# Two-layer recurrent and attention block with dense and mixture-of-experts feed-forward

A Trainium2 kernel in raw Bass, and a series of changes to it. Each change is traced through the code, then its result is given.

The kernel holds 256 tokens as two tiles in `xs` and runs two layers: a recurrent and attention mixer in each, then a dense feed-forward in layer 0 and routed experts in layer 1. SP streams weight units into a ring of seven slots; ACT and DVE split every half unit into `w_hi` and `w_lo`, and PE forms each of their products from three matmuls. ACT also applies the table functions and takes sums of squares, DVE does masking, subtraction and normalisation, and Pool turns the sums into `rstd`. The experts run in a loop of `extras + EXPERTS` items that gathers up to 128 tokens each and adds the results into `y_sum`. All engines are ordered only by hand-written counting semaphores, such as `half_done` for weight halves consumed and `comb_added` for writes of `y_sum`.

## The inputs

The reference program's inputs, by name, type and shape:

~~~text
x: float32 [1, 256, 1024]
positions: int32 [1, 256]
pre_mix_g: float32 [2, 1024]
w_in: float32 [2, 1024, 2560]
conv_w: float32 [2, 4, 512]
conv_b: float32 [2, 512]
w_rgate: float32 [2, 8, 64, 64]
b_rgate: float32 [2, 512]
w_igate: float32 [2, 8, 64, 64]
b_igate: float32 [2, 512]
lru_lambda: float32 [2, 512]
attn_out_g: float32 [2, 512]
lru_out_g: float32 [2, 512]
w_out: float32 [2, 1024, 1024]
post_mix_g: float32 [2, 1024]
pre_ffn_g: float32 [2, 1024]
post_ffn_g: float32 [2, 1024]
dense_w_gate: float32 [1, 1024, 3584]
dense_w_up: float32 [1, 1024, 3584]
dense_w_down: float32 [1, 3584, 1024]
router_w: float32 [1, 1024, 8]
moe_w_gate: float32 [1, 8, 1024, 3584]
moe_w_up: float32 [1, 8, 1024, 3584]
moe_w_down: float32 [1, 8, 3584, 1024]
~~~

## The kernel

This version passes the check below. Parts that the changes do not touch are left out, as marked.

~~~python
from contextlib import ExitStack
import math
import numpy as np
import concourse.bass as bass
from concourse import mybir
F32 = mybir.dt.float32
F32R = mybir.dt.float32r
I32 = mybir.dt.int32
ALU = mybir.AluOpType
ACT = mybir.ActivationFunctionType
AX_X = mybir.AxisListType.X
P = 128
T = 256
TT = T // P
D = 1024
DK = D // P
LAYERS = 2
HEADS, DH = 8, 64
AW = HEADS * DH
LW = 512
LJ = LW // P
ROT = DH // 4
HALF = ROT // 2
TAPS = 4
FF = 3584
EXPERTS = 8
EPS = 1e-6
NEG = -1e30
SCALE = 1.0 / math.sqrt(DH)
UCOLS = 2048
HCOLS = UCOLS // 2
RING = 7
AHEAD = 6
FC = UCOLS // DK
NCH = FF // FC
FPC = FC // P
EC = 512
ENC = FF // EC
ETC = EC // P
C = 128
NCHUNK = -(-T // C)
NCAND = (NCHUNK - 1) * EXPERTS
NEXTRA = (2 * T - 1) // C
NITEM = EXPERTS + NEXTRA
IN_ORDER = [6, 7, 8, 9, 0, 1, 2, 3, 4, 5]
OUT_ORDER = [2, 3, 0, 1]
def dense_units():
    order = [("gate", 0), ("up", 0)]
    for c in range(1, NCH):
        order += [("gate", c), ("up", c), ("down", c - 1)]
    return order + [("down", NCH - 1)]
def expert_units():
    def two(kind, c):
        return [(kind, c, 0), (kind, c, 1)]
    order = two("gate", 0) + two("up", 0)
    for c in range(1, ENC):
        order += two("gate", c) + two("up", c) + two("down", c - 1)
    return order + two("down", ENC - 1)
DENSE_UNITS = dense_units()
EXPERT_UNITS = expert_units()
NEU = len(EXPERT_UNITS)
PRE = []
# ... lines 63 to 67 left out
NPRE = len(PRE)
assert NEU % RING == 0 and (2 * NEU) % AHEAD == 0
PRE_AT = {u: n for n, u in enumerate(PRE)}
PARAM_COLS = [("conv_w", LAYERS * LJ * TAPS),
# ... lines 72 to 74 left out
CONST_COLS = [("ident", P), ("tri", P), ("iota", P), ("mask", T), ("inv_freq", HALF),
              ("first", EXPERTS), ("chunk0", NCAND), ("cand_e", NCAND), ("nth", NEXTRA)]
def columns(table):
    at, out = 0, {}
    for name, n in table:
        out[name] = (at, at + n)
        at += n
    return out, at
PAR, NPAR = columns(PARAM_COLS)
CON, NCON = columns(CONST_COLS)
# ... lines 85 to 87 left out
    def put(name, v):
        a, b = CON[name]
        c[:, a:b] = v
# ... lines 91 to 103 left out
PRE_MIX, ATTN, POST_MIX, PRE_FFN, POST_FFN = range(5)
def stat(layer, which, tt):
    return (layer * 5 + which) * TT + tt
def build(nc, x, positions, consts, params, gains, gate_blocks, in_units, out_units,
          dense_gate, dense_up, dense_down, moe_gate, moe_up, moe_down, out):
    with ExitStack() as ctx:
        def sb(name, shape, dt=F32):
            return ctx.enter_context(nc.sbuf_tensor(name, shape, dt))
        def sem(name):
            return ctx.enter_context(nc.semaphore(name))
# ... lines 114 to 162 left out
        def flat(t):
            return t[:, :, :].rearrange("p a b -> p (a b)")
# ... lines 165 to 180 left out
        psum = ctx.enter_context(nc.psum_tensor("psum", [P, 8, 512], F32))
        ps = [psum[:, i, :] for i in range(8)]
        NORM_BANKS = (0, 1, 6, 7)
        def cc(name, a=None, b=None):
            lo, hi = CON[name]
            return con[:, lo + (a or 0):(lo + b) if b is not None else hi]
        def pc(name, i):
            lo, _ = PAR[name]
            return par[:, lo + i:lo + i + 1]
# ... lines 190 to 276 left out
        def _(sync):
            sync.dma_start(xs[:, 0, :], x[0]).then_inc(x_loaded[0], 16)
            sync.dma_start(xs[:, 1, :], x[1]).then_inc(x_loaded[1], 16)
            sync.dma_start(gain[:, 0, :], gains[0:1].partition_broadcast(P)).then_inc(pre_gain_loaded, 16)
            sync.dma_start(con[:, :], consts).then_inc(consts_loaded, 16)
            sync.dma_start(par[:, :], params).then_inc(params_loaded, 16)
            source = {"gate": dense_gate, "up": dense_up, "down": dense_down}
            for n, (kind, layer, i) in enumerate(PRE):
                if n >= RING:
                    sync.wait_ge(lo_ready, 2 * (n - RING + 1))
                if kind == "in":
                    src = in_units[layer, IN_ORDER[i]]
                elif kind == "out":
                    src = out_units[layer, OUT_ORDER[i]]
                else:
                    src = source[kind][i]
                sync.dma_start(ring[:, n % RING, :], src).then_inc(unit_loaded[n % RING], 16)
            source_e = {"gate": moe_gate, "up": moe_up, "down": moe_down}
            def item_loads(item, expert, units=EXPERT_UNITS):
                for n, (kind, c, i) in enumerate(units):
                    sync.wait_ge(lo_ready, item * (2 * NEU) + 2 * (NPRE + n - RING + 1))
                    sync.dma_start(ring[:, (NPRE + n) % RING, :],
                                   source_e[kind][expert, 2 * c + i]).then_inc(unit_loaded[(NPRE + n) % RING], 16)
            with sync.Fori(0, EXPERTS) as item:
                item_loads(item, item)
            sync.wait_ge(routed, 1)
            extras = sync.value_load(extra_i[0:1, 0:1], min_val=0, max_val=NEXTRA)
            with sync.If(extras > 0):
                with sync.Fori(0, extras) as j:
                    expert = sync.value_load(extra_i[0:1, bass.ds(j + 1, 1)], min_val=0, max_val=EXPERTS - 1)
                    item_loads(j + EXPERTS, expert)
            item_loads(extras + EXPERTS, 0, EXPERT_UNITS[:AHEAD // 2])
            for tt in range(TT):
                sync.wait_ge(x_updated, TT * (2 * LAYERS - 1) + tt + 1)
                sync.dma_start(out[tt], xs[:, tt, :]).then_inc(stored, 16)
            sync.wait_ge(stored, 16 * TT)
        @block.gpsimd
        def _(pool):
            pool.memset(mhalf[:, :], -0.5).then_inc(pool_chain, 1)
            n = 1
            for layer in range(LAYERS):
                for which in (PRE_MIX, ATTN, POST_MIX, PRE_FFN, POST_FFN):
                    width = AW if which == ATTN else D
                    for tt in range(TT):
                        r = stat(layer, which, tt)
                        pool.wait_ge(sumsq_ready, r + 1)
                        pool.tensor_scalar(ms[:, r:r + 1], ssq[:, r:r + 1], 1.0 / width, EPS,
                                           ALU.mult, ALU.add).then_inc(pool_chain, 1)
                        n += 1
                        pool.wait_ge(pool_chain, n)
                        pool.tensor_tensor(rstd[:, r:r + 1], ms[:, r:r + 1], mhalf[:, :],
                                           ALU.pow).then_inc(rstd_ready, 1)
        @block.tensor
        def _(pe):
            def product(dst, stationary, moving, start, stop):
                s_hi, s_lo = stationary
                m_hi, m_lo = moving
                pe.matmul(dst, s_hi, m_hi, start=start, stop=False)
                pe.matmul(dst, s_hi, m_lo, start=False, stop=False)
                return pe.matmul(dst, s_lo, m_hi, start=False, stop=stop)
            def half_at(h):
                return w_hi[:, h % AHEAD, :], w_lo[:, h % AHEAD, :]
            def cols(w, lo, n, width):
                return lambda k: tuple(v[:, k * width + lo:k * width + lo + n] for v in w)
            def hT(k, a=0, b=T):
                return hT_hi[:, k, a:b], hT_lo[:, k, a:b]
            def norm_transposes(layer, which):
                n = 2 * layer + (which == PRE_FFN)
                if n == 0:
                    pe.wait_ge(consts_loaded, 16)
                for tt in range(TT):
                    pe.wait_ge(hn_ready, TT * n + tt + 1)
                    for b, bank in enumerate(NORM_BANKS):
                        for k in (2 * b, 2 * b + 1):
                            mm = pe.transpose(ps[bank][:, (k % 2) * T + tt * P:(k % 2) * T + tt * P + P],
                                              hn[:, tt, k * P:(k + 1) * P], ident)
                        if tt == TT - 1:
                            mm.then_inc(norm_tr, 1)
            def norm_wait(layer, which, s):
                pe.wait_ge(hT_ready, 4 * (2 * layer + (which == PRE_FFN)) + 2 * (s + 1))
            def channels(n, bank, layer=None):
                for s in range(2):
                    if layer is not None:
                        norm_wait(layer, PRE_MIX, s)
                    pe.wait_ge(lo_ready, 2 * n + s + 1)
                    for j in range(2):
                        w = cols(half_at(2 * n + s), j * P, P, FC)
                        for k in range(4):
                            mm = product(ps[bank + j][:, 0:T], w(k), hT(4 * s + k),
                                         start=(s == 0 and k == 0), stop=(s == 1 and k == 3))
                    mm.then_inc(half_done, 1)
            def tokens(n, bank, at, halves=(0, 1)):
                for s in halves:
                    pe.wait_ge(lo_ready, 2 * n + s + 1)
                    w = cols(half_at(2 * n + s), 0, FC, FC)
                    for tt in range(TT):
                        for k in range(4):
                            mm = product(ps[bank + tt][:, at * FC:(at + 1) * FC],
                                         hT(4 * s + k, tt * P, (tt + 1) * P), w(k),
                                         start=(s == 0 and k == 0), stop=(s == 1 and k == 3))
                    mm.then_inc(half_done, 1)
            def last_rows(n, stationary):
                pe.wait_ge(lo_ready, 2 * n + 2)
                for tt in range(TT):
                    for s in range(2):
# ... lines 382 to 388 left out
            def mixer(layer):
# ... lines 390 to 398 left out
                for j in range(LJ):
                    pe.wait_ge(conv_ready, LJ * layer + j + 1)
                    for g in range(2):
                        mm = pe.matmul(ps[j][:, g * T:(g + 1) * T], blocks[:, g, j, :], lru_y[:, j, :],
                                       start=True, stop=True)
                    mm.then_inc(gates_mm, 1)
                pe.wait_ge(gelu_ready, 2 * layer + 1)
                tokens(first + 4, 4, 0)
                tokens(first + 5, 4, 1)
                pe.wait_ge(gelu_ready, 2 * (layer + 1))
                tokens(first + 6, 6, 0)
                tokens(first + 7, 6, 1)
                pe.wait_ge(sigmoids, LJ * (layer + 1))
                tokens(first + 8, 2, 0)
                pe.wait_ge(rec2_ready, layer + 1)
                for j in range(LJ):
                    mm = pe.matmul(ps[0][:, 0:T], ones[:, :], lru_d[:, j, :], start=(j == 0), stop=(j == LJ - 1))
                mm.then_inc(ssR_ready, 1)
                tokens(first + 9, 2, 1, (0,))
                pe.wait_ge(rot_ready, TT * (layer + 1))
                for b in range(4):
                    for t in (2 * b, 2 * b + 1):
                        for tt in range(TT):
                            mm = pe.transpose(ps[4 + b][:, (t % 2) * T + tt * P:(t % 2) * T + tt * P + P],
                                              qk[:, tt, t * P:(t + 1) * P], ident)
                    mm.then_inc(qk_tr, 1)
                tokens(first + 9, 2, 1, (1,))
                pe.wait_ge(qkT_ready, 2 * (layer + 1))
                pe.wait_ge(rmsR_ready, layer + 1)
                def scores(h):
                    if h >= 2:
                        pe.wait_ge(masked_ready, HEADS * layer + h - 1)
                    lo = (h % 2) * DH
                    def q(a, b):
                        return q_hi[lo:lo + DH, h // 2, a:b], q_lo[lo:lo + DH, h // 2, a:b]
                    def k(a, b):
                        return k_hi[lo:lo + DH, h // 2, a:b], k_lo[lo:lo + DH, h // 2, a:b]
                    product(ps[h % 2][:, 0:P], q(0, P), k(0, P), start=True, stop=True)
                    product(ps[h % 2][:, P:3 * P], q(P, T), k(0, T), start=True, stop=True).then_inc(scores_ready, 1)
                def turn(h):
                    pe.wait_ge(probs_ready, HEADS * layer + h + 1)
                    if h >= 2:
                        pe.wait_ge(probsT_ready, HEADS * layer + h - 1)
                    for b in range(3):
                        mm = pe.transpose(ps[4 + h % 2][:, b * P:(b + 1) * P], probs[:, h % 2, b * P:(b + 1) * P], ident)
                    mm.then_inc(probs_tr, 1)
# ... lines 445 to 461 left out
                def project(n, s, k):
# ... lines 463 to 468 left out
                    mm.then_inc(half_done, 1)
                pe.wait_ge(mixR_ready, layer + 1)
                for i in range(3):
                    project(first + 10 + i // 2, i % 2, LJ + i)
# ... lines 473 to 485 left out
            def dense():
                norm_transposes(0, PRE_FFN)
                for n, (kind, c) in enumerate(DENSE_UNITS):
                    n += PRE_AT[("gate", 0, 0)]
                    bank = (0, 6)[c % 2]
                    if kind == "gate" and c >= 2:
                        pe.wait_ge(prod_ready, c - 1)
                    if kind == "down":
                        pe.wait_ge(act_ready, c + 1)
                    if (kind, c) == ("down", NCH - 1):
                        f0 = FPC * (c % 2)
                        last_rows(n, lambda s, tt: (act_hi[:, f0 + s, tt * P:(tt + 1) * P],
                                                    act_lo[:, f0 + s, tt * P:(tt + 1) * P]))
                        continue
                    for s in range(2):
                        if (kind, c) == ("gate", 0):
                            norm_wait(0, PRE_FFN, s)
                        pe.wait_ge(lo_ready, 2 * n + s + 1)
                        if kind == "down":
                            f = FPC * (c % 2) + s
                            for tt in range(TT):
                                a = (act_hi[:, f, tt * P:(tt + 1) * P], act_lo[:, f, tt * P:(tt + 1) * P])
                                for half in range(2):
                                    w = cols(half_at(2 * n + s), half * 512, 512, D)(0)
                                    mm = product(ps[2 + 2 * tt + half], a, w, start=(c == 0 and s == 0),
                                                 stop=False)
                        else:
                            at = T * (kind == "up")
                            for f in range(FPC):
                                w = cols(half_at(2 * n + s), f * P, P, FC)
                                for k in range(4):
                                    mm = product(ps[bank + f][:, at:at + T], w(k), hT(4 * s + k),
                                                 start=(s == 0 and k == 0), stop=(s == 1 and k == 3))
                        mm.then_inc(half_done, 1)
            mixer(0)
            dense()
            mixer(1)
            norm_transposes(1, PRE_FFN)
            norm_wait(1, PRE_FFN, 1)
            for k in range(DK):
                mm = product(ps[4][0:EXPERTS, 0:T], (rw_hi[:, k, :], rw_lo[:, k, :]), hT(k),
                             start=(k == 0), stop=(k == DK - 1))
            mm.then_inc(logitsT_ready, 1)
            pe.wait_ge(logitsT_copied, 1)
            for tt in range(TT):
                mm = pe.transpose(ps[5][:, tt * EXPERTS:(tt + 1) * EXPERTS],
                                  logitsT[0:EXPERTS, tt * P:(tt + 1) * P], ident[0:EXPERTS, 0:EXPERTS])
            mm.then_inc(logits_ready, 1)
            pe.wait_ge(mask_ready, 1)
            pe.matmul(ps[4][:, 0:EXPERTS], cc("tri"), mask_te[:, 0, :], start=True, stop=True)
            pe.matmul(ps[4][:, EXPERTS:2 * EXPERTS], ones[:, :], mask_te[:, 0, :], start=True, stop=False)
            pe.matmul(ps[4][:, EXPERTS:2 * EXPERTS], cc("tri"), mask_te[:, 1, :], start=False, stop=True)
            pe.matmul(ps[4][:, 2 * EXPERTS:3 * EXPERTS], ones[:, :], mask_te[:, 0, :], start=True, stop=False)
            pe.matmul(ps[4][:, 2 * EXPERTS:3 * EXPERTS], ones[:, :], mask_te[:, 1, :],
                      start=False, stop=True).then_inc(slots_mm, 1)
            def gather():
                for b in range(2):
                    for k in range(4):
                        for tt in range(TT):
                            mm = pe.matmul(ps[b][:, k * C:(k + 1) * C],
                                           hn[:, tt, (4 * b + k) * P:(4 * b + k + 1) * P], pick[:, tt, :],
                                           start=(tt == 0), stop=(tt == TT - 1))
                    mm.then_inc(gathered, 1)
# ... lines 549 to 552 left out
            with pe.Fori(0, extras + EXPERTS) as item:
                def turn_prod(c):
                    pe.wait_ge(prod_ready, item * ENC + (NCH + c + 1))
                    for f in range(ETC):
                        mm = pe.transpose(ps[6][:, f * C:(f + 1) * C], prod[:, c % 2, f * P:(f + 1) * P], ident)
                    mm.then_inc(prod_tr, 1)
                for n, (kind, c, i) in enumerate(EXPERT_UNITS):
                    if (kind, c) == ("gate", 0):
                        pe.wait_ge(tok_ready, item * 2 + (i + 1))
                    if (kind, c, i) == ("gate", 1, 0):
                        pe.wait_ge(comb_added, item * 4 + 1)
                    if (kind, c, i) == ("up", c, 0) and c >= 1:
                        turn_prod(c - 1)
# ... lines 566 to 601 left out
        def _(act):
# ... lines 603 to 613 left out
            def load_pre_gain(n):
                act.wait_ge(hn_ready, TT * n)
                act.dma_start(gain[:, 0, :], gains[n:n + 1].partition_broadcast(P)).then_inc(pre_gain_loaded, 16)
            split_next = [0]
            def split_hi(h, item=None):
                n = h // 2
                loaded, done = 16 * (n // RING + 1), h - AHEAD + 1
                if item is not None:
                    loaded, done = item * (16 * NEU // RING) + loaded, item * (2 * NEU) + done
                if h % 2 == 0:
                    act.wait_ge(unit_loaded[n % RING], loaded)
                if h >= AHEAD:
                    act.wait_ge(half_done, done)
                act.activation(w_hi[:, h % AHEAD, :], ring[:, n % RING, (h % 2) * HCOLS:(h % 2 + 1) * HCOLS],
                               ACT.Copy).then_inc(hi_ready, 1)
            def keep_up(units, halves=AHEAD):
                while split_next[0] < 2 * units + halves:
                    split_hi(split_next[0])
                    split_next[0] += 1
            def sumsq(r, rows):
                if r >= 1:
                    act.wait_ge(sumsq_ready, r)
                act.activation(junk[:, 0:rows.free_size()], rows, ACT.Square,
                               accum_out=ssq[:, r:r + 1]).then_inc(sumsq_ready, 1)
            def sumsq_x(layer, which):
                for tt in range(TT):
                    s = 2 * layer + (which == PRE_FFN)
                    if s == 0:
                        act.wait_ge(x_loaded[tt], 16)
                    else:
                        act.wait_ge(x_updated, TT * (s - 1) + tt + 1)
                    sumsq(stat(layer, which, tt), xs[:, tt, :])
            def tokens_of(tt):
                return psum[:, 2 + 2 * tt:4 + 2 * tt, :].rearrange("p a b -> p (a b)")
            def norm_hi(layer, which):
                n = 2 * layer + (which == PRE_FFN)
                for b, bank in enumerate(NORM_BANKS):
                    if n == 0 and b == 2:
                        keep_up(0, 1)
                    act.wait_ge(norm_tr, 4 * n + b + 1)
                    act.activation(hT_hi[:, 2 * b:2 * b + 2, :], ps[bank].rearrange("p (a t) -> p a t", a=2),
                                   ACT.Copy).then_inc(hT_hi_ready, 1)
            def small_functions():
                act.wait_ge(params_loaded, 16)
                a, b = PAR["router_w"]
                act.activation(rw_hi[:, :, :], par[:, a:b].rearrange("p (k e) -> p k e", k=DK),
                               ACT.Copy).then_inc(rw_hi_ready, 1)
                act.wait_ge(angles_ready, 1)
                act.activation(cs[:, :, :, :], small[:, 2:4, :, :], ACT.Sin).then_inc(cs_ready, 1)
                act.wait_ge(explam_ready, 1)
                act.activation(sp[:, 1, :], sp[:, 0, :], ACT.Exp, scale=-1.0).then_inc(explam_ready, 1)
            sumsq_x(0, PRE_MIX)
            def mixer(layer):
# ... lines 667 to 673 left out
                for i in range(2):
                    act.wait_ge(half_done, 2 * (first + i + 1))
                    act.activation(u_pad[:, 2 * i:2 * i + 2, TAPS - 1:], psum[:, 2 * i:2 * i + 2, 0:T],
                                   ACT.Copy).then_inc(u_evac, 1)
                    keep_up(first + i + 1)
                for i in range(2):
# ... lines 680 to 684 left out
                for j in range(LJ):
# ... lines 686 to 688 left out
                    act.activation(lru_b[:, j, :], bank[:, T:2 * T], ACT.Sigmoid,
                                   bias=pc("b_igate", layer * LJ + j)).then_inc(sigmoids, 1)
                act.wait_ge(sigmoids, LJ * (layer + 1))
                for j in range(LJ):
# ... lines 693 to 702 left out
                act.wait_ge(rec_ready, layer + 1)
                act.activation(lru_d[:, :, :], lru_y[:, :, :], ACT.Square).then_inc(rec2_ready, 1)
                for i in range(7, 10):
                    keep_up(first + i)
                act.wait_ge(ssR_ready, layer + 1)
                act.activation(lru_b[:, 0, :], ps[0][:, 0:T], ACT.Sqrt, bias=eps[:, :],
                               scale=1.0 / LW).then_inc(rmsR_ready, 1)
                for i, (bank, hi) in enumerate(((4, q_hi), (6, k_hi))):
                    act.wait_ge(qk_tr, 4 * layer + 2 * (i + 1))
                    act.activation(hi[:, :, :],
                                   psum[:, bank:bank + 2, :].rearrange("p b (a t) -> p (b a) t", a=2),
                                   ACT.Copy).then_inc(qkT_hi_ready, 1)
                act.wait_ge(half_done, 2 * (first + 10))
                act.activation(v_at, psum[:, 2:4, :], ACT.Copy).then_inc(v_evac, 1)
                for h in range(HEADS):
                    if h == 2:
                        act.wait_ge(mixR_f32, layer + 1)
                        act.activation(hT_hi[:, LJ:DK, :], lru_y[:, :, :], ACT.Copy).then_inc(mixR_hi, 1)
                    act.wait_ge(masked_ready, HEADS * layer + h + 1)
                    for tt, c in enumerate((slice(0, P), slice(P, 3 * P))):
                        ins = act.activation(probs[:, h % 2, c], masked[:, h % 2, c], ACT.Exp, scale=SCALE,
                                             bias=negmax[:, h % 2, 2 + tt:3 + tt], accum_out=den[:, h, tt:tt + 1])
                    ins.then_inc(probs_ready, 1)
                for tt in range(TT):
                    act.wait_ge(o_ready, TT * layer + tt + 1)
                    sumsq(stat(layer, ATTN, tt), o_at[:, tt, :])
                keep_up(first + 10)
                keep_up(first + 11)
                for b in range(2):
                    act.wait_ge(o_tr, 2 * layer + b + 1)
                    for k in (2 * b, 2 * b + 1):
                        ins = act.activation(hT_hi[:, k, :], ps[b][:, (k % 2) * T:(k % 2 + 1) * T], ACT.Identity,
                                             scale=pc("attn_out_g", layer * LJ + k))
                    ins.then_inc(mixA_hi, 1)
                keep_up(first + 12)
                keep_up(first + 13)
# ... lines 739 to 749 left out
            for n, (kind, c) in enumerate(DENSE_UNITS):
# ... lines 751 to 757 left out
                if kind == "up":
                    act.wait_ge(prod_ready, c + 1)
                    act.activation(act_hi[:, FPC * (c % 2):FPC * (c % 2 + 1), :],
                                   prod[:, c % 2, :].rearrange("p (f t) -> p f t", f=FPC),
                                   ACT.Copy).then_inc(act_hi_ready, 1)
            act.wait_ge(tile0_done, 2)
            sumsq(stat(0, POST_FFN, 0), tokens_of(0))
# ... lines 765 to 770 left out
            def tok_hi(first):
                for b in range(2):
                    act.wait_ge(gathered, first + (b + 1))
                    act.activation(hT_hi[:, 4 * b:4 * b + 4, 0:C], ps[b].rearrange("p (k c) -> p k c", k=4),
                                   ACT.Copy).then_inc(tok_hi_ready, 1)
            tok_hi(0)
            act.wait_ge(routed, 1)
            extras = act.value_load(extra_i[0:1, 0:1], min_val=0, max_val=NEXTRA)
            with act.Fori(0, extras + EXPERTS) as item:
                def turned_hi(c):
                    act.wait_ge(prod_tr, item * ENC + (c + 1))
                    act.activation(act_hi[:, :, (c % 2) * P:(c % 2 + 1) * P], ps[6].rearrange("p (f c) -> p f c", f=ETC),
                                   ACT.Copy).then_inc(act_hi_ready, 1)
                for n, (kind, c, i) in enumerate(EXPERT_UNITS):
                    if kind == "up" and i == 1:
                        act.wait_ge(half_done, item * (2 * NEU) + 2 * (NPRE + n + 1))
                        act.activation(silu[:, c % 2, :], ps[2 * (c % 2)], ACT.Silu).then_inc(silu_ready, 1)
                    if kind == "gate" and i == 1 and c >= 1:
                        turned_hi(c - 1)
                    if (kind, c, i) == ("down", ENC - 2, 0):
                        turned_hi(ENC - 1)
                    if (kind, c, i) == ("down", 0, 1):
                        act.wait_ge(pick_tr, item + 1)
                        act.activation(pick_gT, ps[7][:, 0:T], ACT.Copy).then_inc(pick_gT_ready, 1)
                    if (kind, c, i) == ("down", ENC - 1, 1):
                        act.wait_ge(half_done, item * (2 * NEU) + 2 * (NPRE + NEU))
                        act.activation(ye[:, 512:D], ps[5], ACT.Copy).then_inc(ye_act, 1)
                    for s in range(2):
                        split_hi(2 * (NPRE + n) + s + AHEAD, item)
                tok_hi(item * 2 + 2)
            act.wait_ge(comb_added, (extras + EXPERTS) * 4 + 1)
            for tt in range(TT):
                sumsq(stat(1, POST_FFN, tt), y_sum[:, tt, :])
        @block.vector
        def _(dve):
            links = [0]
            def link(ins):
                links[0] += 1
                ins.then_inc(dve_chain, 1)
                dve.wait_ge(dve_chain, links[0])
            split_next = [0]
            def split_lo(h, item=None):
                ready = h + 1 if item is None else item * (2 * NEU) + (h + 1)
                dve.wait_ge(hi_ready, ready)
                dve.tensor_tensor(w_lo[:, h % AHEAD, :],
                                  ring[:, (h // 2) % RING, (h % 2) * HCOLS:(h % 2 + 1) * HCOLS],
                                  w_hi[:, h % AHEAD, :].bitcast(F32), ALU.subtract).then_inc(lo_ready, 1)
            def keep_up(units, halves=AHEAD):
                while split_next[0] < 2 * units + halves:
                    split_lo(split_next[0])
                    split_next[0] += 1
            def minus(dst, value, hi):
                return dve.tensor_tensor(dst, value, hi.bitcast(F32), ALU.subtract)
            dve.memset(ones[:, :], 1.0).then_inc(cleared, 1)
# ... lines 825 to 850 left out
            def router_lo():
                dve.wait_ge(rw_hi_ready, 1)
                a, b = PAR["router_w"]
                minus(rw_lo[:, :, :], par[:, a:b].rearrange("p (k e) -> p k e", k=DK), rw_hi[:, :, :])
            la, lb = PAR["lru_lambda"]
            lam = par[:, la:lb]
            def softplus_start():
                dve.wait_ge(params_loaded, 16)
                dve.scalar_tensor_tensor(out=sp[:, 0, :], in0=lam, scalar=-1.0, in1=lam, op0=ALU.mult,
                                         op1=ALU.max).then_inc(explam_ready, 1)
# ... lines 861 to 877 left out
            def normalise(layer, which):
                n = 2 * layer + (which == PRE_FFN)
                dve.wait_ge(pre_gain_loaded, 16 * (n + 1))
                for tt in range(TT):
                    r = stat(layer, which, tt)
                    dve.wait_ge(rstd_ready, r + 1)
                    dve.scalar_tensor_tensor(out=hn[:, tt, :], in0=xs[:, tt, :], scalar=rstd[:, r:r + 1],
                                             in1=gain[:, 0, :], op0=ALU.mult, op1=ALU.mult).then_inc(hn_ready, 1)
                for b, bank in enumerate(NORM_BANKS):
                    if n == 0 and b == 2:
                        keep_up(0, 1)
                    dve.wait_ge(hT_hi_ready, 4 * n + b + 1)
                    minus(hT_lo[:, 2 * b:2 * b + 2, :], ps[bank].rearrange("p (a t) -> p a t", a=2),
                          hT_hi[:, 2 * b:2 * b + 2, :]).then_inc(hT_ready, 1)
            def post_norm(layer, which, src):
                dve.wait_ge(gain_loaded, 16 * (layer + 1))
                g = 1 + (which == POST_FFN)
                for tt in range(TT):
                    r = stat(layer, which, tt)
                    dve.wait_ge(sumsq_ready, r + 1)
                    link(dve.tensor_tensor(hn[:, tt, :], src(tt), gain[:, g, :], ALU.mult))
                    dve.wait_ge(rstd_ready, r + 1)
                    dve.scalar_tensor_tensor(out=xs[:, tt, :], in0=hn[:, tt, :], scalar=rstd[:, r:r + 1],
                                             in1=xs[:, tt, :], op0=ALU.mult, op1=ALU.add).then_inc(x_updated, 1)
            def from_banks(tt):
                return psum[:, 2 + 2 * tt:4 + 2 * tt, :].rearrange("p a b -> p (a b)")
            def rotate(layer, tt):
                heads = qk[:, tt, :].rearrange("p (h d) -> p h d", d=DH)
                t1, t2 = heads[:, :, 0:HALF], heads[:, :, HALF:ROT]
                sin = cs[:, 0, tt, :].unsqueeze(1).to_broadcast([P, 2 * HEADS, HALF])
                cos = cs[:, 1, tt, :].unsqueeze(1).to_broadcast([P, 2 * HEADS, HALF])
                if tt > 0:
# ... lines 910 to 916 left out
            def mixer(layer):
# ... lines 918 to 927 left out
                for j in range(LJ):
# ... lines 929 to 932 left out
                    for t in range(1, TAPS):
                        ins = dve.scalar_tensor_tensor(out=lru_y[:, j, :], in0=u_pad[:, j, t:t + T], scalar=w[t],
                                                       in1=lru_y[:, j, :], op0=ALU.mult, op1=ALU.add)
                        if t < TAPS - 1:
                            link(ins)
                    ins.then_inc(conv_ready, 1)
                    if j % 2 == 1:
                        keep_up(first + j // 2 + 1)
# ... lines 941 to 954 left out
                dve.wait_ge(gelu_ready, 2 * (layer + 1))
                dve.tensor_tensor(lru_y[:, :, :], lru_a[:, :, :], lru_g[:, :, :], ALU.mult).then_inc(rec_ready, 1)
                keep_up(first + 6)
                dve.wait_ge(half_done, 2 * (first + 6))
# ... lines 959 to 962 left out
                dve.tensor_copy(qk[:, :, AW:2 * AW], psum[:, 6:8, :]).then_inc(qk_evac, 1)
                dve.wait_ge(qk_evac, 2 * (layer + 1))
                dve.wait_ge(rec_ready, layer + 1)
                for tt in range(TT):
                    if layer == 0:
                        dve.wait_ge(cs_ready, 1)
                    rotate(layer, tt)
                keep_up(first + 9)
                for i, (bank, hi, lo) in enumerate(((4, q_hi, q_lo), (6, k_hi, k_lo))):
                    dve.wait_ge(qkT_hi_ready, 2 * layer + i + 1)
                    minus(lo[:, :, :], psum[:, bank:bank + 2, :].rearrange("p b (a t) -> p (b a) t", a=2),
                          hi[:, :, :]).then_inc(qkT_ready, 1)
                dve.wait_ge(rmsR_ready, layer + 1)
                link(dve.reciprocal(lru_b[:, 1, :], lru_b[:, 0, :]))
                for j in range(LJ):
                    ins = dve.scalar_tensor_tensor(out=lru_y[:, j, :], in0=lru_y[:, j, :],
                                                   scalar=pc("lru_out_g", layer * LJ + j), in1=lru_b[:, 1, :],
                                                   op0=ALU.mult, op1=ALU.mult)
                ins.then_inc(mixR_f32, 1)
                def mask_head(h):
                    dve.wait_ge(scores_ready, HEADS * layer + h + 1)
                    if h >= 2:
                        dve.wait_ge(probs_ready, HEADS * layer + h - 1)
                    dve.tensor_tensor_reduce(masked[:, h % 2, 0:P], ps[h % 2][:, 0:P], cc("mask", P, T), 1.0, 3 * NEG,
                                             ALU.add, ALU.max, negmax[:, h % 2, 0:1])
                    link(dve.tensor_tensor_reduce(masked[:, h % 2, P:3 * P], ps[h % 2][:, P:3 * P], cc("mask"), 1.0,
                                                  3 * NEG, ALU.add, ALU.max, negmax[:, h % 2, 1:2]))
                    dve.tensor_scalar(negmax[:, h % 2, 2:4], negmax[:, h % 2, 0:2], -SCALE, None,
                                      ALU.mult).then_inc(masked_ready, 1)
                def turned(h):
                    dve.wait_ge(probs_tr, HEADS * layer + h + 1)
                    if h >= 2:
                        dve.wait_ge(pv_done, HEADS * layer + h - 1)
                    dve.tensor_copy(probsT[:, h % 2, :], ps[4 + h % 2][:, 0:3 * P]).then_inc(probsT_ready, 1)
                for h in range(HEADS + 1):
                    if h < HEADS:
                        mask_head(h)
                    if h >= 1:
                        turned(h - 1)
                    if h == 4:
                        dve.wait_ge(mixR_f32, layer + 1)
                        dve.wait_ge(mixR_hi, layer + 1)
                        minus(hT_lo[:, LJ:DK, :], lru_y[:, :, :], hT_hi[:, LJ:DK, :]).then_inc(mixR_ready, 1)
                dve.wait_ge(probs_ready, HEADS * (layer + 1))
                link(dve.reciprocal(rden[:, :, :], den[:, :, :]))
                dve.wait_ge(pv_done, HEADS * (layer + 1))
                for tt in range(TT):
                    dve.tensor_tensor(o_at[:, tt, :].rearrange("p (h d) -> p h d", d=DH),
                                      ps[6 + tt].rearrange("p (h d) -> p h d", d=DH),
                                      rden[:, :, tt:tt + 1].to_broadcast([P, HEADS, DH]),
                                      ALU.mult).then_inc(o_ready, 1)
                for tt in range(TT):
                    r = stat(layer, ATTN, tt)
                    dve.wait_ge(rstd_ready, r + 1)
                    dve.tensor_scalar(o_at[:, tt, :], o_at[:, tt, :], rstd[:, r:r + 1], None,
# ... lines 1018 to 1020 left out
                for b in range(2):
                    dve.wait_ge(mixA_hi, 2 * layer + b + 1)
                    for k in (2 * b, 2 * b + 1):
                        ins = dve.scalar_tensor_tensor(out=hT_lo[:, k, :], in0=ps[b][:, (k % 2) * T:(k % 2 + 1) * T],
                                                       scalar=pc("attn_out_g", layer * LJ + k),
                                                       in1=hT_hi[:, k, :].bitcast(F32),
                                                       op0=ALU.mult, op1=ALU.subtract)
                    ins.then_inc(mixA_ready, 1)
                keep_up(first + 12)
                keep_up(first + 13)
# ... lines 1031 to 1036 left out
            for n, (kind, c) in enumerate(DENSE_UNITS):
                if kind == "up":
                    bank = (0, 6)[c % 2]
                    dve.wait_ge(silu_ready, c + 1)
                    two = [v[:, c % 2, :].rearrange("p (f t) -> p f t", f=FPC) for v in (prod, silu)]
                    dve.tensor_tensor(two[0], two[1], psum[:, bank:bank + 2, T:2 * T], ALU.mult).then_inc(prod_ready, 1)
                if n + 1 < len(DENSE_UNITS):
                    keep_up(n0 + n + 1)
                if kind == "up":
                    f = slice(FPC * (c % 2), FPC * (c % 2 + 1))
                    dve.wait_ge(act_hi_ready, c + 1)
                    minus(act_lo[:, f, :], two[0], act_hi[:, f, :]).then_inc(act_ready, 1)
            post_norm(0, POST_FFN, from_banks)
            dve.wait_ge(x_updated, TT * 2)
            mixer(1)
            dve.memset(y_sum[:, :, :], 0.0).then_inc(comb_added, 1)
            dve.memset(item_slot[:, :, :], -1.0)
            link(dve.memset(item_gate[:, :, :], 0.0))
# ... lines 1055 to 1058 left out
            def col(i):
                return top[:, i, :].unsqueeze(2).to_broadcast([P, TT, EXPERTS])
            first = cc("first").unsqueeze(1).to_broadcast([P, TT, EXPERTS])
            def one_hot(logits, best, dst):
                link(dve.tensor_reduce(top[:, best, :], logits, AX_X, ALU.max))
                link(dve.tensor_tensor(lg[:, 4, :, :], logits, col(best), ALU.is_equal))
                link(dve.tensor_tensor(lg[:, 4, :, :], lg[:, 4, :, :], first, ALU.mult))
                link(dve.tensor_reduce(top[:, 4, :], lg[:, 4, :, :], AX_X, ALU.max))
                link(dve.tensor_tensor(dst, lg[:, 4, :, :], col(4), ALU.is_equal))
# ... lines 1068 to 1080 left out
            def one_hots(dst, item, gated, done):
                for tt in range(TT):
                    g = item_gate[:, tt, bass.ds(item, 1)] if gated else None
                    ins = dve.tensor_scalar(dst[:, tt, :], cc("iota", 0, C), item_slot[:, tt, bass.ds(item, 1)], g,
                                            ALU.is_equal, *([ALU.mult] if gated else []))
                ins.then_inc(done, 1)
            one_hots(pick, 0, False, pick_ready)
            def tok_lo(first):
                for b in range(2):
                    dve.wait_ge(tok_hi_ready, first + (b + 1))
                    minus(hT_lo[:, 4 * b:4 * b + 4, 0:C], ps[b].rearrange("p (k c) -> p k c", k=4),
                          hT_hi[:, 4 * b:4 * b + 4, 0:C]).then_inc(tok_ready, 1)
            def by_chunk(v):
                return v.rearrange("p (m e) -> p m e", e=EXPERTS)
# ... lines 1095 to 1131 left out
            with dve.Fori(0, extras + EXPERTS) as item:
                def turned_lo(c):
                    dve.wait_ge(act_hi_ready, item * ENC + (NCH + c + 1))
                    minus(act_lo[:, :, (c % 2) * P:(c % 2 + 1) * P], ps[6].rearrange("p (f c) -> p f c", f=ETC),
                          act_hi[:, :, (c % 2) * P:(c % 2 + 1) * P]).then_inc(act_ready, 1)
# ... lines 1137 to 1156 left out
                for o, bank in enumerate((2, 3, 6, 7)):
                    tt, half = o // 2, o % 2
                    dst = y_sum[:, tt, half * 512:(half + 1) * 512]
                    dve.wait_ge(comb_ready, item * 4 + (o + 1))
                    dve.tensor_tensor(dst, dst, ps[bank], ALU.add).then_inc(comb_added, 1)
            dve.wait_ge(comb_added, (extras + EXPERTS) * 4 + 1)
            post_norm(1, POST_FFN, lambda tt: y_sum[:, tt, :])
def kernel(**inputs):
# ... lines 1165 to 1168 left out
    def per_partition(v, pieces):
        return v.reshape(LAYERS, pieces, P).transpose(2, 0, 1).reshape(P, LAYERS * pieces)
# ... lines 1171 to 1174 left out
    def columns_in_units(w):
        n, _, cols = w.shape
        return keep(w.reshape(n, DK, P, cols // FC, FC).transpose(0, 3, 2, 1, 4).reshape(n, cols // FC, P, UCOLS))
    def rows_in_units(w):
        n, rows, _ = w.shape
        return keep(w.reshape(n, rows // 256, 2, P, D).transpose(0, 1, 3, 2, 4).reshape(n, rows // 256, P, UCOLS))
    def columns_in_half_units(w):
        n, _, cols = w.shape
        w = w.reshape(n, 2, 4, P, cols // EC, EC).transpose(0, 4, 1, 3, 2, 5)
        return keep(w.reshape(n, 2 * cols // EC, P, UCOLS))
    def gate_block(w):
        return w.reshape(LAYERS, LJ, 2, 64, 64).transpose(0, 2, 3, 1, 4)
# ... lines 1187 to 1204 left out
    args = {n: nc.dram_tensor(n, v.shape, mybir.dt.from_np(v.dtype), kind="ExternalInput").ap()
            for n, v in arrays.items()}
    args["out"] = nc.dram_tensor("out", (TT, P, D), F32, kind="ExternalOutput").ap()
# ... lines 1208 to 1211 left out
~~~

## The check

Each version is built for the chip and then run in the instruction-level simulator with its race detector on. The run must end, and the outputs must be finite and agree with the reference within bounds. A version can fail by a data race (a PSUM bank conflict among them), a semaphore race, a deadlock, NaN or inf, wrong values, a read of memory that it has not written, or a refusal by the build. The simulator fills memory that was never written with NaN and refuses most reads of bytes that still belong to an earlier tile.

## Change 1, to the kernel above

~~~diff
--- before.py
+++ after.py
@@ -305,7 +305,7 @@
                 with sync.Fori(0, extras) as j:
                     expert = sync.value_load(extra_i[0:1, bass.ds(j + 1, 1)], min_val=0, max_val=EXPERTS - 1)
                     item_loads(j + EXPERTS, expert)
-            item_loads(extras + EXPERTS, 0, EXPERT_UNITS[:AHEAD // 2])
+            item_loads(extras + EXPERTS, 0, EXPERT_UNITS[:-(-AHEAD // 2)])
             for tt in range(TT):
                 sync.wait_ge(x_updated, TT * (2 * LAYERS - 1) + tt + 1)
                 sync.dma_start(out[tt], xs[:, tt, :]).then_inc(stored, 16)
@@ -521,8 +521,9 @@
             dense()
             mixer(1)
             norm_transposes(1, PRE_FFN)
-            norm_wait(1, PRE_FFN, 1)
             for k in range(DK):
+                if k % 4 == 0:
+                    norm_wait(1, PRE_FFN, k // 4)
                 mm = product(ps[4][0:EXPERTS, 0:T], (rw_hi[:, k, :], rw_lo[:, k, :]), hT(k),
                              start=(k == 0), stop=(k == DK - 1))
             mm.then_inc(logitsT_ready, 1)
~~~

The router product waits for `hT_ready` once per group of four `k` instead of once for all, and the final `item_loads` slice is written as a rounded-up division. Two things are to be checked: whether `norm_wait(1, PRE_FFN, k // 4)` covers every piece of `hT_hi` and `hT_lo` its group reads, and whether `rw_lo` is written and `ps[4]` is free when the first group starts.

`normalise` raises `hT_ready` once per `b`, by the subtraction that writes `hT_lo[:, 2 * b:2 * b + 2, :]` after ACT's copy into the same pieces of `hT_hi`. At layer 1, `PRE_FFN`, `n` is 3 and twelve increments lie behind. `norm_wait` asks for 14 before `k` = 0 and for 16 before `k` = 4. The PSUM page of the Trainium skill states that the VectorE queue is strict FIFO, so 14 means `b` = 0 and 1, pieces 0 to 3, and 16 adds pieces 4 to 7. Each group reads only pieces already counted.

Starting at 14 gives up two ACT copies and two subtractions, which read `ps[6]` and `ps[7]`. Their loops issue nothing else here, because `keep_up(0, 1)` needs `n == 0`. Any write of `rw_lo` or access to `ps[4]` that 16 put ahead of PE is therefore ahead at 14 too. The transposes use `NORM_BANKS`, without bank 4, and its group runs unbroken from `k == 0` to `k == DK - 1`. The slice `-(-AHEAD // 2)` is 3, as `AHEAD // 2` is.

Verdict: it passes the check.

Result: the version passed the check.

## Change 2, to the kernel above

~~~diff
--- before.py
+++ after.py
@@ -712,6 +712,8 @@
                     act.activation(hi[:, :, :],
                                    psum[:, bank:bank + 2, :].rearrange("p b (a t) -> p (b a) t", a=2),
                                    ACT.Copy).then_inc(qkT_hi_ready, 1)
+                act.wait_ge(mixR_f32, layer + 1)
+                act.activation(hT_hi[:, LJ:DK, :], lru_y[:, :, :], ACT.Copy).then_inc(mixR_hi, 1)
                 act.wait_ge(half_done, 2 * (first + 10))
                 act.activation(v_at, psum[:, 2:4, :], ACT.Copy).then_inc(v_evac, 1)
                 for h in range(HEADS):
~~~

A wait on `mixR_f32` and a copy of `lru_y` into `hT_hi[:, LJ:DK, :]` that increments `mixR_hi` are added before the `v_at` copy, and those at `h == 2` stay. Two things are to be checked: whether `tokens` for unit `first + 9` has finished reading `hT_hi` when the added copy writes, and whether `mixR_hi` at `layer + 1` means that no write of `hT_hi[:, LJ:DK, :]` is outstanding.

PE runs half 0 of unit `first + 9`, then the `qk` transposes, then half 1, which reads `hT(4 * s + k)`: pieces 4 to 7 of `hT_hi`, exactly `hT_hi[:, LJ:DK, :]`. ACT's `qk_tr` wait at `4 * layer + 4` covers half 0 and the transposes. `mixR_f32` adds nothing from PE: DVE raises it after `qkT_hi_ready`, which rests on the same transposes, and `rmsR_ready`, which rests on the earlier `ssR_ready`. The last split of `keep_up(first + 9)` has `h = 2 * (first + 9) + 5` and waits for `half_done` at `2 * (first + 9)`. Half 1 is count `2 * (first + 10)`, and that wait stands one line behind the added copy. The copy may overwrite `hT_hi` while half 1 reads it.

`mixR_hi` now rises twice per layer, so `layer + 1` is met by the first copy in layer 0 and by leftover counts in layer 1. The subtraction at `h == 4` stays behind the second copy through `mask_head(4)`, whose `probs_ready` count of `HEADS * layer + 3` follows ACT's head 2. The unordered write of `hT_hi` against half 1 remains.

Verdict: it fails with a data race.

Result: the version failed with a data race.

~~~text
RaceCondition: Single-core race (core 0)
WRITE(hT_hi) without proper synchronization with prior op READ(hT_hi) which is PE instruction #502, but this WRITE is only synchronized with PE instructions through #500.
Prior Instruction I-1331 :  PE Matmult out=[dt.float32@psum_set+1280:[[4096, 128], [1, 256]]] in=[dt.float32r@w_lo_set+1024:[[6144, 128], [1, 256]], dt.float32r@hT_hi_set+1024:[[2048, 128], [1, 128]]] start_tensor_calc=False stop_tensor_calc=False tile_size=(128, 128) tile_position=(0, 0) 
Current Instruction I-5279 : ACT Activation wait:S[mixR_f32]>=1 out=[dt.float32r@hT_hi_set+1024:[[2048, 128], [1, 1024]]] in=[dt.float32@lru_y_set:[[1024, 128], [1, 1024]], 0, 1, 0] func=ActivationFunctionType.Copy  update:S[mixR_hi]++1
~~~

## Change 3, to the kernel above

~~~diff
--- before.py
+++ after.py
@@ -972,13 +972,14 @@
                     dve.wait_ge(qkT_hi_ready, 2 * layer + i + 1)
                     minus(lo[:, :, :], psum[:, bank:bank + 2, :].rearrange("p b (a t) -> p (b a) t", a=2),
                           hi[:, :, :]).then_inc(qkT_ready, 1)
-                dve.wait_ge(rmsR_ready, layer + 1)
-                link(dve.reciprocal(lru_b[:, 1, :], lru_b[:, 0, :]))
-                for j in range(LJ):
-                    ins = dve.scalar_tensor_tensor(out=lru_y[:, j, :], in0=lru_y[:, j, :],
-                                                   scalar=pc("lru_out_g", layer * LJ + j), in1=lru_b[:, 1, :],
-                                                   op0=ALU.mult, op1=ALU.mult)
-                ins.then_inc(mixR_f32, 1)
+                def lru_normalised():
+                    dve.wait_ge(rmsR_ready, layer + 1)
+                    link(dve.reciprocal(lru_b[:, 1, :], lru_b[:, 0, :]))
+                    for j in range(LJ):
+                        ins = dve.scalar_tensor_tensor(out=lru_y[:, j, :], in0=lru_y[:, j, :],
+                                                       scalar=pc("lru_out_g", layer * LJ + j), in1=lru_b[:, 1, :],
+                                                       op0=ALU.mult, op1=ALU.mult)
+                    ins.then_inc(mixR_f32, 1)
                 def mask_head(h):
                     dve.wait_ge(scores_ready, HEADS * layer + h + 1)
                     if h >= 2:
@@ -999,6 +1000,10 @@
                         mask_head(h)
                     if h >= 1:
                         turned(h - 1)
+                    if h == 1:
+                        lru_normalised()
+                    if h == 6 and layer == LAYERS - 1:
+                        dve.memset(y_sum[:, :, :], 0.0).then_inc(comb_added, 1)
                     if h == 4:
                         dve.wait_ge(mixR_f32, layer + 1)
                         dve.wait_ge(mixR_hi, layer + 1)
~~~

The normalisation of `lru_y` becomes `lru_normalised`, called at `h == 1` in the head loop, and a clear of `y_sum` that increments `comb_added` is added at `h == 6` of the last layer. Two things are to be checked: whether `mixR_f32` is reached without a cycle between the head loops of the two engines, and whether each wait on `comb_added` counts exactly the `y_sum` writes it guards.

ACT computes heads 0 and 1 before it waits on `mixR_f32` at `h == 2`. DVE at `h == 1` runs `mask_head(1)` and `turned(0)`, which need `scores_ready` and PE's `turn(0)`, and that waits on ACT's head 0. `lru_normalised` then waits on `rmsR_ready`, which ACT raised before its head loop. `turned(2)` and the wait on `mixR_hi` come at `h` = 3 and 4, after DVE has raised `mixR_f32`. No cycle forms.

The clear after `mixer(1)` stays, so two memsets raise `comb_added` before the items. Each item adds four: `o` = 0 and 1 write `y_sum[:, 0, :]`, `o` = 2 and 3 write `y_sum[:, 1, :]`. With eight items the full count is 2 + 32 = 34. ACT still waits for `(extras + EXPERTS) * 4 + 1` = 33, which the last item reaches at `o` = 2. The first `sumsq` reads tile 0, complete at 32. The second adds only a wait on `sumsq_ready` and reads all of `y_sum[:, 1, :]`, while the add of `ps[7]` into its columns 512 to 1023 may be outstanding.

Verdict: it fails with a data race.

Result: the version failed with a data race.

~~~text
RaceCondition: Single-core race (core 0)
READ(y_sum) without proper synchronization with prior op WRITE(y_sum) which is DVE instruction #1377, but this READ is only synchronized with DVE instructions through #1376.
Prior Instruction I-7720 : DVE TensorTensor wait:S[comb_ready]>=R[DVE_tmp_7717] out=[dt.float32@y_sum_set+1536:[[2048, 128], [1, 512]]] in=[dt.float32@y_sum_set+1536:[[2048, 128], [1, 512]], dt.float32@psum_set+3584:[[4096, 128], [1, 512]]] op=AluOpType.add  update:S[comb_added]++1
Current Instruction I-6319 : ACT Activation wait:S[sumsq_ready]>=19 out=[dt.float32@lru_b_set:[[1024, 128], [1, 1024]], dt.float32@ssq_set+19:[[20, 128], [1, 1]]] in=[dt.float32@y_sum_set+1024:[[2048, 128], [1, 1024]], 0, 1, 0] func=ActivationFunctionType.Square  update:S[sumsq_ready]++1
  Fil
~~~
